# A change to a kernel

A Trainium2 kernel in Tile for eight cores. Each change is traced through the code before it is run; then its result is given, and at the end why.

## The inputs

From the reference program:

~~~python
D_MODEL = 1024
BATCH = 1
SEQ = 256
DEPTH = 2
PLE_DIM = 256
D_FF = 2816
DA_QK_DIM = 64
DA_V_DIM = 2 * DA_QK_DIM
DA_HEADS = (D_MODEL // 2) // DA_V_DIM
DA_WIDTH = DA_HEADS * DA_V_DIM
SSM_GROUP = 16
SSM_WIDTH = D_MODEL // 4
SSM_GROUPS = SSM_WIDTH // SSM_GROUP
SSM_STATE = 64
SA_HEAD_DIM = 64
SA_WIDTH = D_MODEL // 4
SA_HEADS = SA_WIDTH // SA_HEAD_DIM
IDX_HEADS = 8
IDX_DIM = 32
TOPK_MAX = 256
REL_BUCKETS = 32
REL_MAX_DIST = 128
N_ATT_HEADS = DA_HEADS + SA_HEADS
Q_BLOCK = 128
D_MIX = DA_WIDTH + SSM_WIDTH + SA_WIDTH
ALPHA = (2 * DEPTH) ** 0.25
BETA = (8 * DEPTH) ** -0.25
LN_EPS = 1e-5
IN_SIZES = (DA_HEADS * 2 * DA_QK_DIM, DA_HEADS * 2 * DA_QK_DIM, DA_HEADS * DA_V_DIM,
            SSM_WIDTH,
            SA_HEADS * SA_HEAD_DIM, SA_HEAD_DIM, SA_HEAD_DIM,
            IDX_HEADS * IDX_DIM, IDX_DIM, IDX_HEADS)
IN_COLS = sum(IN_SIZES)
kernel_name = "hybrid_diffattn_s5_dsa_macaron_deepnorm"
~~~

The reference program's inputs, by name, type and shape, before any split over the cores:

~~~text
x: bfloat16 [1, 256, 1024]
p: bfloat16 [2, 1, 256, 256]
rel_bias: bfloat16 [32, 8]
ffn1_w_gate: bfloat16 [2, 1024, 2816]
ffn1_w_up: bfloat16 [2, 1024, 2816]
ffn1_w_down: bfloat16 [2, 2816, 1024]
ln1_g: bfloat16 [2, 1024]
ln1_b: bfloat16 [2, 1024]
w_in: bfloat16 [2, 1024, 2472]
w_o: bfloat16 [2, 1024, 1024]
da_lam_q1: bfloat16 [2, 64]
da_lam_k1: bfloat16 [2, 64]
da_lam_q2: bfloat16 [2, 64]
da_lam_k2: bfloat16 [2, 64]
da_subln_g: bfloat16 [2, 128]
ssm_lam_re: bfloat16 [2, 16, 64]
ssm_lam_im: bfloat16 [2, 16, 64]
ssm_log_dt: bfloat16 [2, 16]
ssm_b_re: bfloat16 [2, 16, 64, 16]
ssm_b_im: bfloat16 [2, 16, 64, 16]
ssm_c_re: bfloat16 [2, 16, 16, 64]
ssm_c_im: bfloat16 [2, 16, 16, 64]
ssm_d: bfloat16 [2, 256]
ssm_w_glu: bfloat16 [2, 256, 256]
ln2_g: bfloat16 [2, 1024]
ln2_b: bfloat16 [2, 1024]
ffn2_w_gate: bfloat16 [2, 1024, 2816]
ffn2_w_up: bfloat16 [2, 1024, 2816]
ffn2_w_down: bfloat16 [2, 2816, 1024]
ple_w_proj: bfloat16 [2, 256, 1024]
ple_w_gate: bfloat16 [2, 1024, 1024]
ln3_g: bfloat16 [2, 1024]
ln3_b: bfloat16 [2, 1024]
~~~

## The kernel

This version passes the check below. Parts that the changes do not touch are left out, as marked.

~~~python
import math
import ml_dtypes
import numpy as np
from concourse import bass, mybir
BF = mybir.dt.bfloat16
F32 = mybir.dt.float32
AF = mybir.ActivationFunctionType
ALU = mybir.AluOpType
AX = mybir.AxisListType
GROUPS = [list(range(8))]
MESH = ("core_a", "core_b", "hbm")
DEPTH, D, SEQ, FS, OWN = 2, 1024, 256, 352, 32
ALPHA = (2 * DEPTH) ** 0.25
EPS = 1e-5
BIG = 1e30
HT = [(0, 128), (128, 128), (256, 96)]
TWO_PI = 6.283185
def input_shard_spec():
    col = (None, None, MESH)
    row = (None, MESH, None)
    return {
        "ffn1_w_gate": col, "ffn1_w_up": col, "ffn1_w_down": row,
        "ffn2_w_gate": col, "ffn2_w_up": col, "ffn2_w_down": row,
        "ple_w_proj": col, "ple_w_gate": col,
        "ssm_lam_re": row, "ssm_lam_im": row, "ssm_log_dt": (None, MESH),
        "ssm_b_re": (None, MESH, None, None), "ssm_b_im": (None, MESH, None, None),
        "ssm_c_re": (None, MESH, None, None), "ssm_c_im": (None, MESH, None, None),
        "ssm_d": (None, MESH),
    }
def _bucket(n):
    if n < 16:
        return n
    v = 16 + int(np.float32(np.log(np.float32(n) / np.float32(16))) / np.float32(math.log(8.0)) * np.float32(16))
    return min(v, 31)
# ... lines 35 to 57 left out
def kernel(tc, ins, outs):
# ... lines 59 to 62 left out
    with ExitStack() as st:
        E = st.enter_context
        cp = E(tc.sbuf_pool(name="cp", bufs=1))
        wp = E(tc.sbuf_pool(name="wp", bufs=1))
        ap_ = E(tc.sbuf_pool(name="act", bufs=1))
        dp = E(tc.tile_pool(name="dp", bufs=1, space=bass.MemoryType.DRAM))
        psA = E(tc.psum_pool(name="psA", bufs=8))
        ET = mybir.EngineType
        E(tc.manual_schedule(engines={ET.PE, ET.Activation, ET.DVE, ET.SP, ET.Pool}))
        T = nc.tensor
        V = nc.vector
        S = nc.scalar
        P = nc.gpsimd
        LD = nc.sync
        def big(name="pa"):
            return psA.tile([128, 512], F32, name="pa")
        def small(dt=F32):
            return psA.tile([128, 512 if dt == F32 else 1024], dt, name="pa")
        SYNC = mybir.DependencyInfo(mybir.DependencyClass.Sync, mybir.DependencyReason.DATA)
        def after(inst, anchor):
            tc.add_manual_dep(inst.ins, anchor.ins.name, SYNC, reason="pacing")
        junk = cp.tile([128, 8], F32, name="junk")
        V.memset(junk[:], 0.0)
        onec = cp.tile([128, 1], F32, name="onec")
        V.memset(onec[:], 1.0)
        mhalf = cp.tile([128, 1], F32, name="mhalf")
        V.memset(mhalf[:], -0.5)
        wrm = cp.tile([128, 512], BF, name="wrm")
        V.memset(wrm[:], 0.0)
        S.activation(junk[:, 0:1], junk[:, 1:2], AF.Exp)
        cst = cp.tile([128, 1152], BF, name="cst")
        kc = nc.inline_tensor(_constants(), name="kernel_consts")
        xt = cp.tile([128, 2, D], BF, name="xt")
# ... lines 96 to 99 left out
        sp16 = cp.tile([128, 3, 2], BF, name="sp16")
        def load_rates():
            for i, n in enumerate(["ssm_lam_re", "ssm_lam_im"]):
                LD.dma_start(out=sp16[:, i, :], in_=ins[n].rearrange("l g p -> (g p) l"), allow_slow_non_contiguous=True)
            ldt = ins["ssm_log_dt"]
            for g in range(2):
                LD.dma_start(out=sp16[64 * g:64 * g + 64, 2, :],
                             in_=bass.AP(ldt.tensor, ldt.offset + g, [[0, 64], [2, 2]]), allow_slow_non_contiguous=True)
        ident = cst[:, 0:128]
# ... lines 109 to 113 left out
        W = {}
        def make_loads(l):
            w = ins["w_in"][l].rearrange("(k p) f -> p k f", p=128)
            L = {}
            def add(key, name, shape, us, parts):
                def mk(i, part):
                    def go():
                        if (key, l) not in W or i == 0:
                            W[(key, l)] = wp.tile(shape, BF, name=name)
                        return part(W[(key, l)])
                    return go
                L[key] = [(mk(i, p), us) for i, p in enumerate(parts)]
# ... lines 126 to 162 left out
        def enqueue(l, items):
            queue.extend((l, k, i) for k, i in items)
        def issue(anchor):
            l, k, i = queue.pop(0)
            go, us = loads[l][k][i]
            d = go()
            if anchor is not None:
                after(d, anchor)
            return us
        credit = [0.0]
        def pump(anchor, us):
            credit[0] += us
            while queue and credit[0] > 0:
                credit[0] -= issue(anchor)
            if not queue:
                credit[0] = 0.0
        def enqueue_mix(l):
            enqueue(l, whole(l, "wsa") + whole(l, "wuk") + whole(l, "wkv") + whole(l, "wq")
                    + whole(l, "p16") + whole(l, "pp16") + whole(l, "wgl") + whole(l, "wo"))
        gate_anchor = [None]
        def wait_for(l, *keys):
            while any(q[0] == l and q[1] in keys for q in queue):
                issue(gate_anchor[0])
        enqueue(0, ffn_order(1))
        for i in range(7):
            issue(None)
            if i == 1:
                load_rates()
        LD.dma_start(out=cst[:, 128:1152], in_=kc[:, 128:1152])
        enqueue_mix(0)
        tio = cp.tile([128, 256], F32, name="tio")
        P.iota(tio[:], pattern=[[1, 256]], base=0, channel_multiplier=0, allow_small_or_imprecise_dtypes=True)
        for _ in range(4):
            issue(None)
        tab = cp.tile([33, 10], BF, name="tab")
        V.memset(tab[:], 0.0)
        V.memset(tab[32:33, :], 1.0)
        P.dma_start(out=tab[0:32, 0:8], in_=ins["rel_bias"])
        lamv = cp.tile([2, 4, 64], BF, name="lamv")
        for i, n in enumerate(["da_lam_q1", "da_lam_k1", "da_lam_q2", "da_lam_k2"]):
            P.dma_start(out=lamv[:, i], in_=ins[n])
        bb16 = cp.tile([128, 2, 2, 16], BF, name="bb16")
        for i, n in enumerate(["ssm_b_re", "ssm_b_im"]):
            P.dma_start(out=bb16[:, :, i, :], in_=ins[n].rearrange("l g p c -> (g p) l c"))
        cc16 = cp.tile([32, 2, 2, 64], BF, name="cc16")
        for i, n in enumerate(["ssm_c_re", "ssm_c_im"]):
            P.dma_start(out=cc16[:, :, i, :], in_=ins[n].rearrange("l g c p -> (g c) l p"))
        dsk16 = cp.tile([32, 2], BF, name="dsk16")
        P.dma_start(out=dsk16[:], in_=ins["ssm_d"].rearrange("l c -> c l"), allow_slow_non_contiguous=True)
        lnraw = cp.tile([128, 128], BF, name="lnraw")
# ... lines 213 to 215 left out
        subg = cp.tile([128, 2, 128], F32, name="subg")
        subr = cp.tile([128, 2, 128], BF, name="subr")
        sg = ins["da_subln_g"]
        P.dma_start(out=subr[:], in_=bass.AP(sg.tensor, sg.offset, [[0, 128], [128, 2], [1, 128]]))
        vpid = V.partition_id()
        def warm(rhs, n):
            pw = small()
            for _ in range(n):
                T.matmul(pw[:], lhsT=rhs[:, 0:128], rhs=rhs, start=True, stop=True)
        warm(wrm[:], 9)
        xg0 = [cp.tile([128, 8, 4, 32], BF, name=f"xg0{i}") for i in range(2)]
        for tt in range(2):
            for a in range(2):
# ... lines 229 to 233 left out
                if a == 0:
                    V.tensor_copy(ov, iv)
                else:
                    S.activation(ov, iv, AF.Copy)
        sp = cp.tile([128, 3, 2], F32, name="sp")
        V.tensor_copy(sp[:], sp16[:])
        lr, li_ = sp[:, 0, :], sp[:, 1, :]
        dt = cp.tile([128, 2], F32, name="dt")
        S.activation(dt[:], sp[:, 2, :], AF.Exp)
        lrd = cp.tile([128, 2], F32, name="lrd")
        V.tensor_tensor(lrd[:], lr, dt[:], ALU.mult)
        mag = cp.tile([128, 2], F32, name="mag")
        S.activation(mag[:], lrd[:], AF.Exp)
        S.activation(junk[:, 0:1], mag[:, 0:1], AF.Silu, scale=0.0)
        MAGIC = 12582912.0
        def frac_neg(o, i, tmp):
            V.tensor_scalar(tmp, i, MAGIC, None, ALU.add)
            V.tensor_scalar(tmp, tmp, MAGIC, None, ALU.subtract)
            V.tensor_tensor(o, tmp, i, ALU.subtract)
        cyc = cp.tile([128, 2], F32, name="cyc")
        V.tensor_tensor(cyc[:], li_, dt[:], ALU.mult)
        V.tensor_scalar(cyc[:], cyc[:], 1.0 / (2 * math.pi), None, ALU.mult)
        tmp2 = cp.tile([128, 2], F32, name="tmp2")
        fr = cp.tile([128, 2], F32, name="fr")
        frac_neg(fr[:], cyc[:], tmp2[:])
        V.tensor_scalar(fr[:], fr[:], -1.0, None, ALU.mult)
        cosT, sinT, magT, cosB, sinB = {}, {}, {}, {}, {}
        def prep_angles(l):
            ph = ap_.tile([128, 2, 256], F32, name="ee")
            V.tensor_scalar(ph[:, 0], tio[:], fr[:, l:l + 1], None, ALU.mult)
            V.tensor_scalar(ph[:, 1], ph[:, 0], 0.25, None, ALU.add)
            tm = ap_.tile([128, 2, 256], F32, name="bus")
            nf = ap_.tile([128, 2, 256], F32, name="r1")
            frac_neg(nf[:], ph[:], tm[:])
            sc = cp.tile([128, 2, 256], F32, name=f"sc{l}")
            S.activation(sc[:], nf[:], AF.Sin, scale=-TWO_PI)
            sinT[l] = sc[:, 0]
            cosT[l] = sc[:, 1]
            return sc
        def prep_rot(l, sc):
            mt = cp.tile([128, 256], F32, name=f"mt{l}")
            P.tensor_scalar(mt[:], tio[:], 0.0, mag[:, l:l + 1], ALU.mult, ALU.add)
            magT[l] = mt
            scb = cp.tile([128, 2, 256], BF, name=f"scb{l}")
            V.tensor_copy(scb[:], sc[:])
            sinB[l] = scb[:, 0]
            cosB[l] = scb[:, 1]
        sc0 = prep_angles(0)
        res0 = cp.tile([128, 8, 32], F32, name="res0")
        params = dict(bbT={}, cT={})
        def prep_ln():
            for a in range(2):
                V.tensor_copy(res0[:, 4 * a:4 * a + 4, :].unsqueeze(1), xg0[a][:, bass.ds(vpid, 1), :, :])
            pl = small(BF)
            T.transpose(pl[:, 0:128], lnraw[:], ident)
            lnp = cp.tile([128, 128], F32, name="lnp")
            V.tensor_copy(lnp[:], pl[:, 0:128])
            params["lnp"] = lnp
            pb = small()
            T.matmul(pb[0:10, :], lhsT=tab[:], rhs=onehot, start=True, stop=True)
            rev = cp.tile([10, 512], BF, name="rev")
            V.tensor_copy(rev[:], pb[0:10, :])
            rev_d = dp.tile([10, 512], BF, name="rev_d")
            LD.dma_start(out=rev_d[:], in_=rev[:])
            prep_rot(0, sc0)
            prep_ssm(0)
            params["rev_d"] = rev_d
        def load_ub():
            rev_d = params["rev_d"]
            ub = cp.tile([128, 3, 480], BF, name="ub")
            rd = rev_d[:]
            LD.dma_start(out=ub[0:64, 2, :], in_=bass.AP(rd.tensor, rd.offset + 31 + 4096, [[512, 2], [-1, 32], [1, 480]]))
            for i in range(2):
                LD.dma_start(out=ub[:, i, :], in_=bass.AP(rd.tensor, rd.offset + 31 + i * 2048, [[512, 4], [-1, 32], [1, 480]]))
            params["ub"] = ub
        lng = lambda i, l: params["lnp"][:, 16 * i + 8 * l:16 * i + 8 * l + 8]
        def prep_ssm(l):
            if l == 0:
                gm = cp.tile([32, 2], F32, name="gm")
# ... lines 313 to 317 left out
            q = cp.tile([128, 10], F32, name=f"q{l}")
# ... lines 319 to 331 left out
            bd = cp.tile([128, 2, 32], BF, name=f"bd{l}")
            P.memset(bd[:], 0.0)
            t16 = cp.tile([128, 4, 16], F32, name=f"t16{l}")
# ... lines 335 to 344 left out
            cb = cp.tile([32, 2, 2, 64], BF, name=f"cb{l}")
# ... lines 346 to 348 left out
        def prep_io(l):
            pt = small(BF)
            for i in range(2):
                T.transpose(pt[0:32, 128 * i:128 * i + 128], params[("bd", l)][:, i, :], ident)
            pt2 = small(BF)
            for i in range(2):
                T.transpose(pt2[:, 32 * i:32 * i + 32], params[("cb", l)][:, i].rearrange("p g d -> p (g d)"), cst[0:32, 0:32])
            bt = cp.tile([32, 2, 128], BF, name=f"bt{l}")
            V.tensor_copy(bt[:].rearrange("p a b -> p (a b)"), pt[0:32, 0:256])
            params["bbT"][l] = bt
            ct_ = cp.tile([128, 3, 32], BF, name=f"ct{l}")
            V.tensor_copy(ct_[:, 0], pt2[:, 0:32])
            V.tensor_scalar(ct_[:, 1:3].rearrange("p a b -> p (a b)"), pt2[:, 0:64], -1.0, None, ALU.mult)
            params["cT"][l] = ct_
        def prep_mix():
            ub = params["ub"]
            lamp = cp.tile([2, 2, 64], F32, name="lamp")
            V.tensor_tensor(lamp[:, 0], lamv[:, 0], lamv[:, 1], ALU.mult)
            V.tensor_tensor(lamp[:, 1], lamv[:, 2], lamv[:, 3], ALU.mult)
            lams = cp.tile([2, 2], F32, name="lams")
            V.tensor_reduce(lams[:], lamp[:], AX.X, ALU.add)
            lame = cp.tile([2, 2], F32, name="lame")
            S.activation(lame[:], lams[:], AF.Exp)
            dsk = cp.tile([32, 2], F32, name="dsk")
            V.tensor_copy(dsk[:], dsk16[:])
            dgs = cp.tile([32, 2, 32], BF, name="dgs")
            for l in range(2):
                V.tensor_scalar(dgs[:, l], cst[0:32, 0:32], dsk[:, l:l + 1], None, ALU.mult)
            prep_io(0)
            for l in range(2):
                li = 0.8 - 0.6 * math.exp(-0.3 * l)
                S.activation(subg[:, l], subr[:, l], AF.Copy, scale=(1.0 - li) * math.sqrt(128.0))
            lamr = cp.tile([2, 1], F32, name="lamr")
            lsel = cp.tile([2, 2], F32, name="lsel")
            V.tensor_tensor(lamr[:], lame[:, 0:1], lame[:, 1:2], ALU.subtract)
            V.tensor_copy(lsel[:], cst[0:2, 0:2])
            lo = cp.tile([2, 128], F32, name="lo")
            V.memset(lo[:], 1.0)
            V.tensor_scalar(lsel[:], lsel[:], lamr[:], None, ALU.mult)
            pb = small()
            T.matmul(pb[:, 0:2], lhsT=lo[:], rhs=lsel[:], start=True, stop=True)
            lam = cp.tile([128, 2], F32, name="lam")
            for l in range(2):
                li = 0.8 - 0.6 * math.exp(-0.3 * l)
                V.tensor_scalar(lam[:, l:l + 1], pb[:, l:l + 1], -1.0, -li, ALU.mult, ALU.add)
            nb = cp.tile([128, 2, 256], BF, name="nb")
            nbm = cp.tile([32, 256], BF, name="nbm")
            V.tensor_copy(nbm[:], ub[0:32, 2, bass.ds(224 - 32 * vpid, 256)])
            V.tensor_copy(nb[:], ub[:, 0:2, bass.ds(224 - 32 * vpid, 256)])
            params.update(dgs=dgs, lam=lam, nb=nb, nbm=nbm)
        def prep_ple(l):
            wait_for(l, "p16", "pp16")
            p16, pp16 = W[("p16", l)], W[("pp16", l)]
            pt = small(BF)
            for tt in range(2):
                for c in range(2):
                    T.transpose(pt[:, (2 * c + tt) * 128:(2 * c + tt + 1) * 128],
                                p16[:, tt, 128 * c:128 * c + 128], ident)
            pT = ap_.tile([128, 2, 256], BF, name="pT")
            S.activation(pT[:].rearrange("p a b -> p (a b)"), pt[:, 0:512], AF.Copy)
            return pT, pp16
        def ple_proj(pT, pp16):
            pj = small()
            for c in range(2):
                T.matmul(pj[:, 0:256], lhsT=pp16[:, c, :], rhs=pT[:, c, :], start=c == 0, stop=c == 1)
            pjs = cp.tile([128, 256], F32, name="pjs")
            S.activation(pjs[:], pj[:, 0:256], AF.Copy, scale=0.5)
            return pjs
        def exchange(send, recv, gather):
            pat = dict(repeat="R p j t -> S p R j t") if gather else dict(rearrange="R p S j t -> S p R j t")
            with tc.collective(replica_groups=GROUPS, shared_outs=[r[:] for r in recv], sems=len(send)) as cc:
                for i, (s, r) in enumerate(zip(send, recv)):
                    cc.remote_dma_broadcast_einops(r[:], s[:], remote_sem=cc.sems[i], **pat)
                    cc.wait_inc(cc.sems[i], 16, acquire=[r[:]])
        def ffn(xg, n, l, ple=None, post=None, fast=True):
# ... lines 424 to 427 left out
            sA = ap_.tile([128, 8, nA, 32], BF, name=f"sA{nA}")
            sB = ap_.tile([128, 8, 4, 32], BF, name="sB")
            hs = ap_.tile([128, 3, 256], BF, name="hs")
            pg = [[small() for _ in range(2)] for _ in range(3)]
            sils = [ap_.tile([128, 256], F32, name=f"sil{i}") for i in range(3)]
# ... lines 433 to 444 left out
            if ple is not None:
# ... lines 446 to 449 left out
                th = ap_.tile([128, 256], F32, name="th")
                S.activation(th[:], pz[:, 0:256], AF.Tanh, scale=0.5)
            pys = [small() for _ in range(2)]
            def down(j, i0, i1):
                for i in range(i0, i1):
                    s = HT[i][1]
                    mm = T.matmul(pys[j][:, 0:256], lhsT=wd[0:s, i, 128 * j:128 * j + 128], rhs=hs[0:s, i, :],
                                  start=i == 0, stop=i == 2)
                return mm
            def evac(j):
                dst = (sA if j < 4 else sB)[:, :, j % 4, :]
                src = pys[j][:, 0:256].rearrange("p (s t) -> p s t", s=8)
                if j % 2 == 0:
                    S.activation(dst, src, AF.Copy)
                else:
                    V.tensor_copy(dst, src)
# ... lines 466 to 480 left out
            rA = ap_.tile([128, 8, nA, 32], BF, name=f"rA{nA}")
            rB = ap_.tile([128, 8, 4, 32], BF, name="rB")
            exchange([sA, sB], [rA, rB], False)
            S.activation(junk[:, 1:2], junk[:, 3:4], AF.Sqrt, scale=0.0, bias=onec[:])
            if post is not None:
                post()
            zs = []
            for a, r in enumerate((rA, rB)):
                z = small()
                zv = z[:, 0:128].rearrange("p (j t) -> p j t", j=4)
                for s in range(8):
                    mm = T.matmul(zv, lhsT=ident, rhs=r[:, s, 0:4, :], start=s == 0, stop=(s == 7 and ple is None))
                if ple is not None:
                    T.matmul(zv, lhsT=ident, rhs=rA[:, 4 * a:4 * a + 4, 4, :], start=False, stop=True)
                zs.append(zv)
                if a == 0:
                    pump(mm, 3.2)
                    warm(wrm[:], 3)
            return zs
        def ln(zs, res, i, l, nxt, last=False, scaled=False):
            zf = ap_.tile([128, 8, 32], F32, name="zf")
            zb = ap_.tile([128, 8, 32], BF, name="zb")
            sq = ap_.tile([128, 8, 32], BF, name="sq")
            pm, pq = small(), small()
            for a in range(2):
                h = slice(4 * a, 4 * a + 4)
                if scaled:
                    V.tensor_tensor(zf[:, h], res[:, h], zs[a], ALU.add)
                else:
                    V.scalar_tensor_tensor(zf[:, h], res[:, h], ALPHA, zs[a], ALU.mult, ALU.add)
                S.activation(sq[:, h], zf[:, h], AF.Square)
                V.tensor_copy(zb[:, h], zf[:, h])
                for k in range(4 * a, 4 * a + 4):
                    T.matmul(pm[:, 0:32], lhsT=ones_d, rhs=zb[:, k, :], start=k == 0, stop=k == 7)
                for k in range(4 * a, 4 * a + 4):
                    T.matmul(pq[:, 0:32], lhsT=ones_d, rhs=sq[:, k, :], start=k == 0, stop=k == 7)
            m2 = ap_.tile([128, 32], F32, name="m2")
            mean = pm[:, 0:32]
            S.activation(m2[:], pm[:, 0:32], AF.Square)
            var = ap_.tile([128, 32], F32, name="var")
            V.scalar_tensor_tensor(var[:], pq[:, 0:32], EPS, m2[:], ALU.add, ALU.subtract)
            rs = ap_.tile([128, 32], F32, name="rs")
            S.activation(var[:], var[:], AF.Sqrt)
            bc = lambda v: v.unsqueeze(1).broadcast_to([128, 4, 32])
            gb = lambda v, h: v[:, h].unsqueeze(2).broadcast_to([128, 4, 32])
            g, b = lng(2 * i, l), lng(2 * i + 1, l)
            zc = ap_.tile([128, 8, 32], F32, name="zc")
            xn = ap_.tile([128, 8, 32], F32, name="xn")
            xa = [ap_.tile([128, 4, 32], BF, name=f"xa{a}") for a in range(2)]
            h0, h1 = slice(0, 4), slice(4, 8)
            V.tensor_tensor(zc[:, h0], zf[:, h0], bc(mean), ALU.subtract)
            V.tensor_tensor(zc[:, h1], zf[:, h1], bc(mean), ALU.subtract)
            V.tensor_tensor(zc[:, h0], zc[:, h0], gb(g, h0), ALU.mult)
            P.tensor_tensor(zc[:, h1], zc[:, h1], gb(g, h1), ALU.mult)
            V.reciprocal(rs[:], var[:])
            V.tensor_tensor(xn[:, h0], zc[:, h0], bc(rs[:]), ALU.mult)
            V.tensor_tensor(xa[0][:], xn[:, h0], gb(b, h0), ALU.add)
            V.tensor_tensor(xn[:, h1], zc[:, h1], bc(rs[:]), ALU.mult)
            gate_anchor[0] = V.tensor_tensor(xa[1][:], xn[:, h1], gb(b, h1), ALU.add)
            if last:
                return xa, None, None
            warm(wrm[:], 9 if nxt == AF.Exp else 13)
            xg = [ap_.tile([128, 8, 4, 32], BF, name=f"xg{a}") for a in range(2)]
            exchange(xa, xg, True)
            S.activation(junk[:, 1:2], var[:, 0:1], nxt, scale=0.0)
            resn = ap_.tile([128, 8, 32], F32, name="resn")
            V.tensor_tensor(resn[:], xn[:], b.unsqueeze(2).broadcast_to([128, 8, 32]), ALU.add)
            return xa, xg, resn
        def mixer(l, xa, xg, res):
            dgs, nlam, nb, nbm, bbT, cT = (params[k] for k in ("dgs", "lam", "nb", "nbm", "bbT", "cT"))
            own = lambda k: xa[k // 4][:, k % 4, :]
            allx = lambda k: xg[k // 4][:, :, k % 4, :]
            boost = 2.0 if l == 0 else 1.2
            wsa, wuk, wkv = W[("wsa", l)], W[("wuk", l)], W[("wkv", l)]
            pqi = small()
            for h in range(8):
# ... lines 557 to 559 left out
            qix = ap_.tile([64, 256], BF, name="qix")
            V.tensor_copy(qix[32:64, :], pqi[32:64, 0:256])
            pu = small()
            for a in range(2):
                for k in range(4 * a, 4 * a + 4):
                    mm = T.matmul(pu[:, 0:256], lhsT=wuk[:, k, :], rhs=allx(k), start=k == 0, stop=k == 7)
                pump(mm, 0.8 * boost)
            uk = ap_.tile([128, 256], BF, name="uk")
            S.activation(uk[:], pu[:, 0:256], AF.Copy)
            u16 = uk[0:32, :]
            pw = small()
            for k in range(8):
                for hh in range(4):
                    T.matmul(pw[32 * hh:32 * hh + 32, 0:2], lhsT=own(k),
                             rhs=wsa[:, k, 672:680].rearrange("p (j h) -> p h j", j=2)[:, hh, :],
                             start=k == 0, stop=k == 7, tile_position=(0, 32 * hh), skip_group_check=True)
            wi = ap_.tile([128, 2], F32, name="wi")
            V.tensor_scalar(wi[:], pw[:, 0:2], 0.0625, None, ALU.mult)
            wsel = ap_.tile([128, 2, 32], BF, name="wsel")
# ... lines 579 to 581 left out
            def keys(k0, k1):
                for k in range(k0, k1):
                    mm = T.matmul(pkl[0:64, 0:256], lhsT=wkv[:, k, 0:64], rhs=allx(k), start=k == 0, stop=k == 7)
                return mm
            keys(0, 2)
            rel = ap_.tile([128, 2, 256], BF, name="rel")
            pis = [small(), small()]
            for j in range(2):
                T.matmul(pis[j][:, 0:256], lhsT=qix[32:64, 128 * j:128 * j + 128], rhs=uk[32:64, :],
                         start=True, stop=True, tile_position=(32, 0))
            S.activation(rel[:, 0], pis[0][:, 0:256], AF.Relu)
            V.tensor_scalar(rel[:, 1], pis[1][:, 0:256], 0.0, None, ALU.max)
            pbu = big()
            for i in range(2):
                T.matmul(pbu[:, 256 * i:256 * i + 256], lhsT=bbT[l][:, i, :], rhs=u16, start=True, stop=True)
            bus = ap_.tile([128, 2, 256], BF, name="bus16")
            S.activation(bus[:].rearrange("p a b -> p (a b)"), pbu[:], AF.Copy)
            keys(2, 5)
            ptk = small()
            for j in range(2):
                T.matmul(ptk[0:32, 0:256], lhsT=wsel[:, j], rhs=rel[:, j], start=j == 0, stop=j == 1)
            mm = keys(5, 8)
            ksd = ap_.tile([64, 1, 256], BF, name="ksd")
            S.activation(ksd[:, 0], pkl[0:64, 0:256], AF.Copy)
            pump(mm, boost)
            pvl = small()
            for tt in range(2):
                for k in range(8):
                    for r in range(4):
                        mm = T.matmul(pvl[32 * r:32 * r + 32, 128 * tt:128 * tt + 128], lhsT=xg[k // 4][:, 4 * tt + r, k % 4, :],
                                      rhs=wkv[:, k, 64:192], start=k == 0, stop=k == 7, tile_position=(0, 32 * r),
                                      skip_group_check=True)
            pump(mm, boost)
            vsd = ap_.tile([128, 2, 64], BF, name="vsd")
            vsh = ap_.tile([128, 2, 64], BF, name="vsh")
            pvv = pvl[:, 0:256].rearrange("p (a b) -> p a b", a=2)
            S.activation(vsd[:], pvv[:, :, 0:64], AF.Copy)
            S.activation(vsh[:], pvv[:, :, 64:128], AF.Copy)
            ka = ap_.tile([64, 8, 1, 256], BF, name="ka")
            va = ap_.tile([128, 8, 2, 64], BF, name="va")
            exchange([ksd, vsd], [ka, va], True)
            work = [ap_.tile([32, 256], F32, name=f"work{i}") for i in range(2)]
            def top8(i, fill=None, fill2=None):
                m8 = ap_.tile([32, 8], F32, name=f"m8{i % 2}")
                V.max(m8[:], work[i % 2][:])
                if fill is not None:
                    fill()
                V.match_replace(work[(i + 1) % 2][:], m8[:], work[i % 2][:], -3e38)
                if fill2 is not None:
                    fill2()
            bcs = lambda a: a.unsqueeze(1).broadcast_to([128, 2, 256])
            r1 = ap_.tile([128, 2, 256], BF, name="r1b")
            r2 = ap_.tile([128, 2, 256], BF, name="r2b")
            wri = ap_.tile([128, 2, 256], BF, name="wri")
            zz = ap_.tile([128, 2, 256], BF, name="zz")
            o1 = ap_.tile([128, 2, 256], BF, name="o1")
            o2 = ap_.tile([128, 2, 256], BF, name="o2")
            scan = lambda i: V.tensor_tensor_scan(zz[:, i], magT[l][:], wri[:, i], 0.0, ALU.mult, ALU.add)
            V.tensor_tensor(work[0][:], ptk[0:32, 0:256], nbm[:], ALU.subtract)
            top8(0, lambda: V.tensor_tensor(r1[:], bus[:], bcs(cosB[l]), ALU.mult),
                 lambda: V.tensor_tensor(r2[:], bus[:], bcs(sinB[l]), ALU.mult))
            top8(1, lambda: V.tensor_tensor(wri[:, 0], r1[:, 0], r2[:, 1], ALU.add),
                 lambda: V.tensor_tensor(wri[:, 1], r1[:, 1], r2[:, 0], ALU.subtract))
            top8(2, lambda: scan(0), lambda: scan(1))
            P.tensor_tensor(o1[:], zz[:], bcs(cosB[l]), ALU.mult)
            top8(3, lambda: V.tensor_tensor(o2[:], zz[:], bcs(sinB[l]), ALU.mult))
            wait_for(l, "wq")
            wq = W[("wq", l)]
            pq = small()
# ... lines 651 to 653 left out
            qd = ap_.tile([64, 2, 128], BF, name="qd")
            for b in range(2):
                S.activation(qd[:, b], pq[64 * b:64 * b + 64, 0:128], AF.Copy, scale=-0.125)
            pqs = small()
            for h in range(4):
# ... lines 659 to 661 left out
            qs = ap_.tile([128, 128], BF, name="qs")
            S.activation(qs[64:128, :], pqs[64:128, 0:128], AF.Copy, scale=-0.125)
            psc = [small(), small()]
            for c in range(2):
                T.matmul(psc[c][:, 0:256], lhsT=ident, rhs=nb[:, 0, :], start=True, stop=False, skip_group_check=True)
                for h in range(4):
                    mm = T.matmul(psc[c][32 * h:32 * h + 32, 0:256], lhsT=qd[:, c, 32 * h:32 * h + 32],
                                  rhs=ka[:, 2 * h + c, 0, :], start=False, stop=True, tile_position=(0, 32 * h), skip_group_check=True)
            pump(mm, 1.5 * boost)
            ps2 = small()
            T.matmul(ps2[:, 0:256], lhsT=ident, rhs=nb[:, 1, :], start=True, stop=False, skip_group_check=True)
            for h in range(4):
                mm = T.matmul(ps2[32 * h:32 * h + 32, 0:256], lhsT=qs[64:128, 32 * h:32 * h + 32], rhs=uk[64:128, :],
                              start=False, stop=False, tile_position=(64, 32 * h), skip_group_check=True)
            pump(mm, boost)
            ple_t, ple_p = prep_ple(l)
            py = small()
            T.matmul(py[0:32, 0:256], lhsT=dgs[:, l], rhs=u16, start=True, stop=False)
            seq = [(1, o2[:, 1]), (2, o2[:, 0]), (0, o1[:, 0]), (2, o1[:, 1])]
            for i, (c, r) in enumerate(seq):
                mm = T.matmul(py[0:32, 0:256], lhsT=cT[l][:, c, :], rhs=r, start=False, stop=i == 3)
            pump(mm, 1.5 * boost)
            y = py[0:32, 0:256]
            mn = ap_.tile([128, 2], F32, name="mn")
            sm = ap_.tile([128, 2], F32, name="sm")
            ee = ap_.tile([128, 2, 256], F32, name="ee")
            y2 = ap_.tile([32, 256], F32, name="y2")
            ysd = ap_.tile([32, 8, 1, 32], BF, name="ysd")
            def least(c):
                V.tensor_reduce(mn[:, c:c + 1], psc[c][:, 0:256], AX.X, ALU.min)
            def expo(c):
                S.activation(ee[:, c], psc[c][:, 0:256], AF.Exp, scale=-1.0, bias=mn[:, c:c + 1],
                             accum_out=sm[:, c:c + 1])
            rc = ap_.tile([128, 2], F32, name="rc")
            aa = ap_.tile([128, 256], BF, name="aa")
            top8(4, lambda: least(0), lambda: least(1))
            expo(0)
            expo(1)
            def norm0():
                V.reciprocal(rc[:], sm[:])
                V.tensor_tensor(rc[:, 1:2], rc[:, 1:2], nlam[:, l:l + 1], ALU.mult)
            S.activation(y2[:], y, AF.Square, scale=math.sqrt(0.044715))
            top8(5, None, norm0)
            S.activation(ee[:, 0], ee[:, 0], AF.Copy, scale=rc[:, 0:1])
            top8(6, lambda: V.scalar_tensor_tensor(y2[:], y2[:], 1.0, y, ALU.add, ALU.mult),
                 lambda: V.scalar_tensor_tensor(aa[:], ee[:, 1], rc[:, 1:2], ee[:, 0], ALU.mult, ALU.add))
            S.activation(y2[:], y2[:], AF.Tanh, scale=math.sqrt(2.0 / math.pi))
            top8(7, lambda: V.scalar_tensor_tensor(ysd[:].rearrange("p a b c -> p (a b c)"), y2[:], 1.0, y, ALU.add, ALU.mult))
            yrv = ap_.tile([32, 8, 1, 32], BF, name="yrv")
            exchange([ysd], [yrv], False)
            pen = ap_.tile([32, 256], BF, name="pen")
            V.tensor_scalar(pen[:], work[0][:], -2e38, BIG, ALU.is_gt, ALU.mult)
            pat = small(BF)
            for c in range(2):
                T.transpose(pat[:, 128 * c:128 * c + 128], aa[:, 128 * c:128 * c + 128], ident)
            aT = ap_.tile([128, 2, 128], BF, name="aT")
            S.activation(aT[:].rearrange("p a b -> p (a b)"), pat[:, 0:256], AF.Copy)
            po = small()
            for h in range(4):
                for c in range(2):
                    mm = T.matmul(po[32 * h:32 * h + 32, 0:128], lhsT=aT[:, c, 32 * h:32 * h + 32],
                                  rhs=va[:, 2 * h:2 * h + 2, c, :], start=c == 0, stop=c == 1,
                                  tile_position=(0, 32 * h), skip_group_check=True)
            pump(mm, 1.2)
            osq = ap_.tile([128, 128], BF, name="osq")
            ms = ap_.tile([128, 1], F32, name="ms")
            S.activation(osq[:], po[:, 0:128], AF.Square, accum_out=ms[:])
            ors = ap_.tile([128, 1], F32, name="ors")
            V.tensor_scalar(ms[:], ms[:], 128.0 * EPS, None, ALU.add)
            P.tensor_tensor(ors[:], ms[:], mhalf[:], ALU.pow)
            T.matmul(ps2[:, 0:256], lhsT=tiled_i, rhs=pen[:], start=False, stop=True, skip_group_check=True)
            mn2 = ap_.tile([128, 1], F32, name="mn2")
            sm2 = ap_.tile([128, 1], F32, name="sm2")
            e2 = ap_.tile([128, 256], F32, name="e2")
            V.tensor_reduce(mn2[:], ps2[:, 0:256], AX.X, ALU.min)
            S.activation(e2[:], ps2[:, 0:256], AF.Exp, scale=-1.0, bias=mn2[:], accum_out=sm2[:])
            pyr = small()
            for s in range(8):
                T.matmul(pyr[32 * (s % 4):32 * (s % 4) + 32, 32 * (s // 4):32 * (s // 4) + 32], lhsT=cst[0:32, 1064:1096],
                         rhs=yrv[:, s, 0, :], start=True, stop=True, tile_position=(0, 32 * (s % 4)), skip_group_check=True)
            yl = ap_.tile([128, 2, 32], BF, name="yl")
            S.activation(yl[:].rearrange("p a b -> p (a b)"), pyr[:, 0:64], AF.Copy)
            yh = ap_.tile([128, 64], F32, name="yh")
            V.tensor_scalar(yh[:], pyr[:, 0:64], 0.5, None, ALU.mult)
            wait_for(l, "wgl")
            wgl = W[("wgl", l)]
            pzz = small()
            for c in range(2):
                for k in range(2):
                    T.matmul(pzz[:, 32 * c:32 * c + 32], lhsT=wgl[:, k, 128 * c:128 * c + 128], rhs=yl[:, k, :],
                             start=k == 0, stop=k == 1)
            ob = ap_.tile([128, 128], BF, name="ob")
            V.scalar_tensor_tensor(ob[:], po[:, 0:128], ors[:], subg[:, l, :], ALU.mult, ALU.mult)
            pod = small(BF)
            T.transpose(pod[:, 0:128], ob[:], ident)
            pr = ap_.tile([128, 256], BF, name="pr")
            V.reciprocal(sm2[:], sm2[:])
            V.tensor_scalar(pr[:], e2[:], sm2[:], None, ALU.mult)
            zg = ap_.tile([128, 64], F32, name="zg")
            S.activation(zg[:], pzz[:, 0:64], AF.Tanh, scale=0.5)
            oss = ap_.tile([128, 2, 32], BF, name="oss")
            P.tensor_tensor(zg[:], zg[:], yh[:], ALU.mult)
            P.tensor_tensor(oss[:].rearrange("p a b -> p (a b)"), zg[:], yh[:], ALU.add)
            oda = ap_.tile([128, 4, 32], BF, name="oda")
            V.tensor_copy(oda[:].rearrange("p a b -> p (a b)"), pod[:, 0:128])
            ppt = small(BF)
            for c in range(2):
                T.transpose(ppt[:, 128 * c:128 * c + 128], pr[:, 128 * c:128 * c + 128], ident)
            prT = ap_.tile([128, 2, 2, 2, 32], BF, name="prT")
            V.tensor_copy(prT[:].rearrange("p c a b q -> p (c a b q)"), ppt[:, 0:256])
            S.activation(junk[:, 2:3], junk[:, 3:4], AF.Sqrt, scale=0.0, bias=onec[:])
            wait_for(l, "wo")
            wo = W[("wo", l)]
            def project(z, a, chunks):
                for j in range(4):
                    for i, (k, r) in enumerate(chunks):
                        mm = T.matmul(z[:, 32 * j:32 * j + 32], lhsT=wo[:, k, 128 * (4 * a + j):128 * (4 * a + j) + 128],
                                      rhs=r, start=i == 0, stop=i == len(chunks) - 1)
                return z[:, 0:128].rearrange("p (j t) -> p j t", j=4), mm
            first = [(h, oda[:, h, :]) for h in range(4)] + [(4 + c, oss[:, c, :]) for c in range(2)]
            zr = ap_.tile([128, 8, 32], F32, name="zr")
            pos = small()
            for a in range(2):
                zd, mm = project(small(), a, first)
                h = slice(4 * a, 4 * a + 4)
                if a == 0:
# ... lines 788 to 791 left out
                    osa = ap_.tile([128, 2, 32], BF, name="osa")
# ... lines 793 to 828 left out
        fo = ap_.tile([128, 2, 128], BF, name="fo")
# ... lines 830 to 834 left out
        fg = ap_.tile([128, 8, 2, 128], BF, name="fg")
# ... lines 836 to 841 left out
~~~

## The check

Each version is built for the chip and then run in the instruction-level simulator with its race detector on. The run must end, and the outputs must be finite and agree with the reference within bounds. A version can fail by a data race, a semaphore race, a deadlock, NaN or inf, wrong values, a read of memory that it has not written, or a refusal by the build. The simulator fills memory that was never written with NaN and refuses most reads of bytes that still belong to an earlier tile. Tile gives a tile its slot at its first write; tiles of one tag take their slots in the order in which the code first writes them, while other ready work may be reordered; a deadlock over slots is found when the kernel is built.

## Change 1, to the kernel above

~~~diff
--- before.py
+++ after.py
@@ -180,6 +180,7 @@
             enqueue(l, whole(l, "wsa") + whole(l, "wuk") + whole(l, "wkv") + whole(l, "wq")
                     + whole(l, "p16") + whole(l, "pp16") + whole(l, "wgl") + whole(l, "wo"))
         gate_anchor = [None]
+        rest_anchor = [None]
         def wait_for(l, *keys):
             while any(q[0] == l and q[1] in keys for q in queue):
                 issue(gate_anchor[0])
@@ -244,6 +245,13 @@
         V.tensor_tensor(lrd[:], lr, dt[:], ALU.mult)
         mag = cp.tile([128, 2], F32, name="mag")
         S.activation(mag[:], lrd[:], AF.Exp)
+        lamp = cp.tile([2, 2, 64], F32, name="lamp")
+        V.tensor_tensor(lamp[:, 0], lamv[:, 0], lamv[:, 1], ALU.mult)
+        V.tensor_tensor(lamp[:, 1], lamv[:, 2], lamv[:, 3], ALU.mult)
+        lams = cp.tile([2, 2], F32, name="lams")
+        V.tensor_reduce(lams[:], lamp[:], AX.X, ALU.add)
+        lame = cp.tile([2, 2], F32, name="lame")
+        S.activation(lame[:], lams[:], AF.Exp)
         S.activation(junk[:, 0:1], mag[:, 0:1], AF.Silu, scale=0.0)
         MAGIC = 12582912.0
         def frac_neg(o, i, tmp):
@@ -279,6 +287,13 @@
             sinB[l] = scb[:, 0]
             cosB[l] = scb[:, 1]
         sc0 = prep_angles(0)
+        lamr = cp.tile([2, 1], F32, name="lamr")
+        lsel = cp.tile([2, 2], F32, name="lsel")
+        V.tensor_tensor(lamr[:], lame[:, 0:1], lame[:, 1:2], ALU.subtract)
+        V.tensor_copy(lsel[:], cst[0:2, 0:2])
+        lo = cp.tile([2, 128], F32, name="lo")
+        V.memset(lo[:], 1.0)
+        V.tensor_scalar(lsel[:], lsel[:], lamr[:], None, ALU.mult)
         res0 = cp.tile([128, 8, 32], F32, name="res0")
         params = dict(bbT={}, cT={})
         def prep_ln():
@@ -286,6 +301,12 @@
                 V.tensor_copy(res0[:, 4 * a:4 * a + 4, :].unsqueeze(1), xg0[a][:, bass.ds(vpid, 1), :, :])
             pl = small(BF)
             T.transpose(pl[:, 0:128], lnraw[:], ident)
+            pb = small()
+            T.matmul(pb[:, 0:2], lhsT=lo[:], rhs=lsel[:], start=True, stop=True)
+            lam = params["lam"] = cp.tile([128, 2], F32, name="lam")
+            for l in range(2):
+                li = 0.8 - 0.6 * math.exp(-0.3 * l)
+                V.tensor_scalar(lam[:, l:l + 1], pb[:, l:l + 1], -1.0, -li, ALU.mult, ALU.add)
             lnp = cp.tile([128, 128], F32, name="lnp")
             V.tensor_copy(lnp[:], pl[:, 0:128])
             params["lnp"] = lnp
@@ -362,13 +383,6 @@
             params["cT"][l] = ct_
         def prep_mix():
             ub = params["ub"]
-            lamp = cp.tile([2, 2, 64], F32, name="lamp")
-            V.tensor_tensor(lamp[:, 0], lamv[:, 0], lamv[:, 1], ALU.mult)
-            V.tensor_tensor(lamp[:, 1], lamv[:, 2], lamv[:, 3], ALU.mult)
-            lams = cp.tile([2, 2], F32, name="lams")
-            V.tensor_reduce(lams[:], lamp[:], AX.X, ALU.add)
-            lame = cp.tile([2, 2], F32, name="lame")
-            S.activation(lame[:], lams[:], AF.Exp)
             dsk = cp.tile([32, 2], F32, name="dsk")
             V.tensor_copy(dsk[:], dsk16[:])
             dgs = cp.tile([32, 2, 32], BF, name="dgs")
@@ -378,24 +392,11 @@
             for l in range(2):
                 li = 0.8 - 0.6 * math.exp(-0.3 * l)
                 S.activation(subg[:, l], subr[:, l], AF.Copy, scale=(1.0 - li) * math.sqrt(128.0))
-            lamr = cp.tile([2, 1], F32, name="lamr")
-            lsel = cp.tile([2, 2], F32, name="lsel")
-            V.tensor_tensor(lamr[:], lame[:, 0:1], lame[:, 1:2], ALU.subtract)
-            V.tensor_copy(lsel[:], cst[0:2, 0:2])
-            lo = cp.tile([2, 128], F32, name="lo")
-            V.memset(lo[:], 1.0)
-            V.tensor_scalar(lsel[:], lsel[:], lamr[:], None, ALU.mult)
-            pb = small()
-            T.matmul(pb[:, 0:2], lhsT=lo[:], rhs=lsel[:], start=True, stop=True)
-            lam = cp.tile([128, 2], F32, name="lam")
-            for l in range(2):
-                li = 0.8 - 0.6 * math.exp(-0.3 * l)
-                V.tensor_scalar(lam[:, l:l + 1], pb[:, l:l + 1], -1.0, -li, ALU.mult, ALU.add)
             nb = cp.tile([128, 2, 256], BF, name="nb")
             nbm = cp.tile([32, 256], BF, name="nbm")
             V.tensor_copy(nbm[:], ub[0:32, 2, bass.ds(224 - 32 * vpid, 256)])
             V.tensor_copy(nb[:], ub[:, 0:2, bass.ds(224 - 32 * vpid, 256)])
-            params.update(dgs=dgs, lam=lam, nb=nb, nbm=nbm)
+            params.update(dgs=dgs, nb=nb, nbm=nbm)
         def prep_ple(l):
             wait_for(l, "p16", "pp16")
             p16, pp16 = W[("p16", l)], W[("pp16", l)]
@@ -495,7 +496,7 @@
                 zs.append(zv)
                 if a == 0:
                     pump(mm, 3.2)
-                    warm(wrm[:], 3)
+                    warm(wrm[:], 0 if l == 0 and n == 1 else 3)
             return zs
         def ln(zs, res, i, l, nxt, last=False, scaled=False):
             zf = ap_.tile([128, 8, 32], F32, name="zf")
@@ -544,13 +545,13 @@
             exchange(xa, xg, True)
             S.activation(junk[:, 1:2], var[:, 0:1], nxt, scale=0.0)
             resn = ap_.tile([128, 8, 32], F32, name="resn")
-            V.tensor_tensor(resn[:], xn[:], b.unsqueeze(2).broadcast_to([128, 8, 32]), ALU.add)
+            rest_anchor[0] = V.tensor_tensor(resn[:], xn[:], b.unsqueeze(2).broadcast_to([128, 8, 32]), ALU.add)
             return xa, xg, resn
         def mixer(l, xa, xg, res):
             dgs, nlam, nb, nbm, bbT, cT = (params[k] for k in ("dgs", "lam", "nb", "nbm", "bbT", "cT"))
             own = lambda k: xa[k // 4][:, k % 4, :]
             allx = lambda k: xg[k // 4][:, :, k % 4, :]
-            boost = 2.0 if l == 0 else 1.2
+            pump(rest_anchor[0], 3.0)
             wsa, wuk, wkv = W[("wsa", l)], W[("wuk", l)], W[("wkv", l)]
             pqi = small()
             for h in range(8):
@@ -563,7 +564,6 @@
             for a in range(2):
                 for k in range(4 * a, 4 * a + 4):
                     mm = T.matmul(pu[:, 0:256], lhsT=wuk[:, k, :], rhs=allx(k), start=k == 0, stop=k == 7)
-                pump(mm, 0.8 * boost)
             uk = ap_.tile([128, 256], BF, name="uk")
             S.activation(uk[:], pu[:, 0:256], AF.Copy)
             u16 = uk[0:32, :]
@@ -603,7 +603,6 @@
             mm = keys(5, 8)
             ksd = ap_.tile([64, 1, 256], BF, name="ksd")
             S.activation(ksd[:, 0], pkl[0:64, 0:256], AF.Copy)
-            pump(mm, boost)
             pvl = small()
             for tt in range(2):
                 for k in range(8):
@@ -611,12 +610,11 @@
                         mm = T.matmul(pvl[32 * r:32 * r + 32, 128 * tt:128 * tt + 128], lhsT=xg[k // 4][:, 4 * tt + r, k % 4, :],
                                       rhs=wkv[:, k, 64:192], start=k == 0, stop=k == 7, tile_position=(0, 32 * r),
                                       skip_group_check=True)
-            pump(mm, boost)
             vsd = ap_.tile([128, 2, 64], BF, name="vsd")
             vsh = ap_.tile([128, 2, 64], BF, name="vsh")
             pvv = pvl[:, 0:256].rearrange("p (a b) -> p a b", a=2)
             S.activation(vsd[:], pvv[:, :, 0:64], AF.Copy)
-            S.activation(vsh[:], pvv[:, :, 64:128], AF.Copy)
+            pump(S.activation(vsh[:], pvv[:, :, 64:128], AF.Copy), 3.6)
             ka = ap_.tile([64, 8, 1, 256], BF, name="ka")
             va = ap_.tile([128, 8, 2, 64], BF, name="va")
             exchange([ksd, vsd], [ka, va], True)
@@ -643,8 +641,8 @@
             top8(1, lambda: V.tensor_tensor(wri[:, 0], r1[:, 0], r2[:, 1], ALU.add),
                  lambda: V.tensor_tensor(wri[:, 1], r1[:, 1], r2[:, 0], ALU.subtract))
             top8(2, lambda: scan(0), lambda: scan(1))
-            P.tensor_tensor(o1[:], zz[:], bcs(cosB[l]), ALU.mult)
-            top8(3, lambda: V.tensor_tensor(o2[:], zz[:], bcs(sinB[l]), ALU.mult))
+            for i in range(2):
+                P.tensor_tensor(o1[:, i], zz[:, i], cosB[l], ALU.mult)
             wait_for(l, "wq")
             wq = W[("wq", l)]
             pq = small()
@@ -667,20 +665,17 @@
                 for h in range(4):
                     mm = T.matmul(psc[c][32 * h:32 * h + 32, 0:256], lhsT=qd[:, c, 32 * h:32 * h + 32],
                                   rhs=ka[:, 2 * h + c, 0, :], start=False, stop=True, tile_position=(0, 32 * h), skip_group_check=True)
-            pump(mm, 1.5 * boost)
+            pump(mm, 2.6)
             ps2 = small()
             T.matmul(ps2[:, 0:256], lhsT=ident, rhs=nb[:, 1, :], start=True, stop=False, skip_group_check=True)
             for h in range(4):
                 mm = T.matmul(ps2[32 * h:32 * h + 32, 0:256], lhsT=qs[64:128, 32 * h:32 * h + 32], rhs=uk[64:128, :],
                               start=False, stop=False, tile_position=(64, 32 * h), skip_group_check=True)
-            pump(mm, boost)
-            ple_t, ple_p = prep_ple(l)
             py = small()
             T.matmul(py[0:32, 0:256], lhsT=dgs[:, l], rhs=u16, start=True, stop=False)
             seq = [(1, o2[:, 1]), (2, o2[:, 0]), (0, o1[:, 0]), (2, o1[:, 1])]
             for i, (c, r) in enumerate(seq):
                 mm = T.matmul(py[0:32, 0:256], lhsT=cT[l][:, c, :], rhs=r, start=False, stop=i == 3)
-            pump(mm, 1.5 * boost)
             y = py[0:32, 0:256]
             mn = ap_.tile([128, 2], F32, name="mn")
             sm = ap_.tile([128, 2], F32, name="sm")
@@ -694,19 +689,22 @@
                              accum_out=sm[:, c:c + 1])
             rc = ap_.tile([128, 2], F32, name="rc")
             aa = ap_.tile([128, 256], BF, name="aa")
-            top8(4, lambda: least(0), lambda: least(1))
+            top8(3, lambda: V.tensor_tensor(o2[:], zz[:], bcs(sinB[l]), ALU.mult), lambda: least(0))
+            top8(4, lambda: least(1))
             expo(0)
             expo(1)
+            S.activation(y2[:], y, AF.Square, scale=math.sqrt(0.044715))
             def norm0():
                 V.reciprocal(rc[:], sm[:])
                 V.tensor_tensor(rc[:, 1:2], rc[:, 1:2], nlam[:, l:l + 1], ALU.mult)
-            S.activation(y2[:], y, AF.Square, scale=math.sqrt(0.044715))
             top8(5, None, norm0)
             S.activation(ee[:, 0], ee[:, 0], AF.Copy, scale=rc[:, 0:1])
-            top8(6, lambda: V.scalar_tensor_tensor(y2[:], y2[:], 1.0, y, ALU.add, ALU.mult),
-                 lambda: V.scalar_tensor_tensor(aa[:], ee[:, 1], rc[:, 1:2], ee[:, 0], ALU.mult, ALU.add))
+            V.scalar_tensor_tensor(y2[:], y2[:], 1.0, y, ALU.add, ALU.mult)
             S.activation(y2[:], y2[:], AF.Tanh, scale=math.sqrt(2.0 / math.pi))
-            top8(7, lambda: V.scalar_tensor_tensor(ysd[:].rearrange("p a b c -> p (a b c)"), y2[:], 1.0, y, ALU.add, ALU.mult))
+            ple_t, ple_p = prep_ple(l)
+            top8(6, lambda: V.scalar_tensor_tensor(aa[:], ee[:, 1], rc[:, 1:2], ee[:, 0], ALU.mult, ALU.add),
+                 lambda: V.scalar_tensor_tensor(ysd[:].rearrange("p a b c -> p (a b c)"), y2[:], 1.0, y, ALU.add, ALU.mult))
+            top8(7)
             yrv = ap_.tile([32, 8, 1, 32], BF, name="yrv")
             exchange([ysd], [yrv], False)
             pen = ap_.tile([32, 256], BF, name="pen")
@@ -722,7 +720,6 @@
                     mm = T.matmul(po[32 * h:32 * h + 32, 0:128], lhsT=aT[:, c, 32 * h:32 * h + 32],
                                   rhs=va[:, 2 * h:2 * h + 2, c, :], start=c == 0, stop=c == 1,
                                   tile_position=(0, 32 * h), skip_group_check=True)
-            pump(mm, 1.2)
             osq = ap_.tile([128, 128], BF, name="osq")
             ms = ap_.tile([128, 1], F32, name="ms")
             S.activation(osq[:], po[:, 0:128], AF.Square, accum_out=ms[:])
@@ -734,15 +731,21 @@
             sm2 = ap_.tile([128, 1], F32, name="sm2")
             e2 = ap_.tile([128, 256], F32, name="e2")
             V.tensor_reduce(mn2[:], ps2[:, 0:256], AX.X, ALU.min)
+            ob = ap_.tile([128, 128], BF, name="ob")
+            V.scalar_tensor_tensor(ob[:], po[:, 0:128], ors[:], subg[:, l, :], ALU.mult, ALU.mult)
+            pod = small(BF)
+            T.transpose(pod[:, 0:128], ob[:], ident)
+            oda = ap_.tile([128, 4, 32], BF, name="oda")
+            V.tensor_copy(oda[:].rearrange("p a b -> p (a b)"), pod[:, 0:128])
             S.activation(e2[:], ps2[:, 0:256], AF.Exp, scale=-1.0, bias=mn2[:], accum_out=sm2[:])
             pyr = small()
             for s in range(8):
                 T.matmul(pyr[32 * (s % 4):32 * (s % 4) + 32, 32 * (s // 4):32 * (s // 4) + 32], lhsT=cst[0:32, 1064:1096],
                          rhs=yrv[:, s, 0, :], start=True, stop=True, tile_position=(0, 32 * (s % 4)), skip_group_check=True)
             yl = ap_.tile([128, 2, 32], BF, name="yl")
-            S.activation(yl[:].rearrange("p a b -> p (a b)"), pyr[:, 0:64], AF.Copy)
+            pump(S.activation(yl[:].rearrange("p a b -> p (a b)"), pyr[:, 0:64], AF.Copy), 3.0)
             yh = ap_.tile([128, 64], F32, name="yh")
-            V.tensor_scalar(yh[:], pyr[:, 0:64], 0.5, None, ALU.mult)
+            S.activation(yh[:], pyr[:, 0:64], AF.Copy, scale=0.5)
             wait_for(l, "wgl")
             wgl = W[("wgl", l)]
             pzz = small()
@@ -750,10 +753,6 @@
                 for k in range(2):
                     T.matmul(pzz[:, 32 * c:32 * c + 32], lhsT=wgl[:, k, 128 * c:128 * c + 128], rhs=yl[:, k, :],
                              start=k == 0, stop=k == 1)
-            ob = ap_.tile([128, 128], BF, name="ob")
-            V.scalar_tensor_tensor(ob[:], po[:, 0:128], ors[:], subg[:, l, :], ALU.mult, ALU.mult)
-            pod = small(BF)
-            T.transpose(pod[:, 0:128], ob[:], ident)
             pr = ap_.tile([128, 256], BF, name="pr")
             V.reciprocal(sm2[:], sm2[:])
             V.tensor_scalar(pr[:], e2[:], sm2[:], None, ALU.mult)
@@ -762,8 +761,6 @@
             oss = ap_.tile([128, 2, 32], BF, name="oss")
             P.tensor_tensor(zg[:], zg[:], yh[:], ALU.mult)
             P.tensor_tensor(oss[:].rearrange("p a b -> p (a b)"), zg[:], yh[:], ALU.add)
-            oda = ap_.tile([128, 4, 32], BF, name="oda")
-            V.tensor_copy(oda[:].rearrange("p a b -> p (a b)"), pod[:, 0:128])
             ppt = small(BF)
             for c in range(2):
                 T.transpose(ppt[:, 128 * c:128 * c + 128], pr[:, 128 * c:128 * c + 128], ident)
~~~

### Trace

1. The diff, in order.
 - `rest_anchor` is a new one-element list, later set to the `resn` add.
 - `lamp`, `lams`, `lame`, `lamr`, `lsel`, `lo` (pool `cp`) move from `prep_mix` to the setup code. The matmul into `pb` and the `lam` evacuation move to `prep_ln`, and `lam` is now stored through `params["lam"]`.
 - `warm` runs 0 matmuls in the first FFN of layer 0.
 - `mixer` drops `boost` and most `pump` calls. New pumps are anchored on `resn`, the `vsh` copy and the `yl` copy; the pump on the second `psc` group stays, with 2.6 in place of `1.5 * boost`.
 - `o1` is formed per half on Pool. `top8(3, ...)`, which writes `o2`, leaves its place before `wait_for(l, "wq")` and reappears after the `py` matmuls, carrying `least(0)`.
 - `top8(4)`, `top8(6)` and `top8(7)` change their fills. `prep_ple` moves after the second Tanh.
 - `ob`, `pod`, `oda` move before the `e2` exponential. `yh` moves from Vector to Scalar.

2. Lambda setup. `lamv` is filled by four `P.dma_start` calls written before the moved `lamp` products, so the write precedes the read under the same name. `lame` is `[2, 2]`, and `lamr` takes column 0 minus column 1. `lsel` copies `cst[0:2, 0:2]`, a part of `ident = cst[:, 0:128]`. The printed load covers only columns 128 to 1151; the load of the first 128 is among the left-out lines. That load's position is therefore not decided here.

3. Does the moved `pb` matmul have legal operands and a reader in time? `lhsT=lo[:]` is `[2, 128]`, `rhs=lsel[:]` is `[2, 2]`, and the output is `[128, 2]` fp32, 8 bytes per partition in one bank. The two `V.tensor_scalar` evacuations follow before `pb` is rebound to the one-hot product. The first tile's readers are already recorded, so rebinding the Python name loses nothing. `params["lam"]` is set in `prep_ln`, which also sets `params["rev_d"]` needed by `load_ub`, whose `ub` is needed by `prep_mix`. `params.update(dgs=..., nb=..., nbm=...)` does not erase `lam`.

4. `warm(wrm[:], 0)` calls `small()` and writes nothing. A tile takes its slot at its first write, so this one takes none of the eight `pa` slots.

5. Pumps. `rest_anchor[0]` is set by every `ln` that is not last; `mixer` receives `xg` and `res`, which only such an `ln` returns. The anchor `vsh` is a Scalar instruction and has an `.ins` like the others. What the queue holds at each new pump depends partly on `make_loads` and other left-out lines, so slot reuse among weight tiles is not decided by the print. `boost` has no remaining use in the printed lines.

6. The scan outputs and `o1`. The two `scan` calls in `top8(2)` write `zz[:, 0]` and `zz[:, 1]`. The new loop runs with i=0 and i=1: `P.tensor_tensor(o1[:, i], zz[:, i], cosB[l], ALU.mult)`. Each operand is `[128, 256]` bf16 in SBUF, legal for Pool, which may not touch PSUM. Both halves of `o1` are written before the `py` matmuls in the text. This closes for `o1`.

7. Who writes `o2` before its first read? Its declaration `o2 = ap_.tile([128, 2, 256], BF, name="o2")` writes nothing. Before the change the sole write was `top8(3, lambda: V.tensor_tensor(o2[:], zz[:], bcs(sinB[l]), ALU.mult))`, ahead of `wait_for(l, "wq")`. That line is now deleted there. The next lines written are `pq`, `qd`, `pqs`, `qs`, `psc`, `ps2`, then `py`:
 - `T.matmul(py[0:32, 0:256], lhsT=dgs[:, l], rhs=u16, start=True, stop=False)`
 - `seq = [(1, o2[:, 1]), (2, o2[:, 0]), (0, o1[:, 0]), (2, o1[:, 1])]`
 - trip i=0: rhs is `o2[:, 1]`; trip i=1: rhs is `o2[:, 0]`; trips 2 and 3 read `o1`.
 The write comes only afterwards, in `top8(3, lambda: V.tensor_tensor(o2[:], ...), lambda: least(0))`.

8. Could the lambda run earlier than its text? `top8` calls `fill()` inside its own body, after `V.max`, so the write is traced when `top8(3, ...)` is called. Could the `py` loop be deferred? It is plain Python, traced where it stands, and no function wraps it. In the left-out stretch after `pq` (the printed gap of three lines around the `pq` matmuls and again around `pqs`) the context shows query projections; no printed line writes `o2` there.

9. Could dependency tracking repair it? Dependencies come from the access history: a read depends on writes traced before it. The read of `o2` has none before it, and the later Vector write only gains a write-after-read edge. The matmul is thus ordered before the producer, on every schedule, and PE is under `manual_schedule` as well. In layer 0 `o2` is the only tile of its name, with bufs=1, so no earlier tile supplies stale finite data under that name. The tile has not even been given a slot when it is first read. In layer 1 the call makes a new `o2` tile with the same inversion.

10. The remaining reorderings. `top8` parity holds: i=3 reads `work[1]` and writes `work[0]`, i=4 reads `work[0]`, and i=7 ends in `work[0]`, which `pen` reads. `least(0)` and `least(1)` follow the `psc` matmuls, and both precede their `expo`. `norm0` reads `sm` after both exponentials. `y2` goes Square on Scalar, multiply on Vector, Tanh on Scalar, then `ysd`, each written after its input.

11. `prep_ple` writes a PSUM tile and `pT`. At that point `ps2`, `py` and the new `pt` are the printed tiles still to be read, three of eight slots, and its Scalar copy drains `pt` without waiting for anything later on Vector.

12. The early `ob` reads `po`, `ors` and `subg`; `ors` was written on Pool just above. `pod` is transposed before `pyr`, and neither `ob` nor `ors` depends on `pyr`, so no cycle appears. `yh` on Scalar reads PSUM and writes SBUF fp32, which the Trainium skill allows for that engine; `yl` and `yh` now read the bank from one engine.

13. Weighing: the one certain fault is step 7. The first two accumulating matmuls into `py` consume `o2` before any instruction has written it. It is met in the first mixer, on every schedule. Its natural form is a read of unwritten tile memory, stopped at build or in simulation; NaN through `py` into `ysd` would be the next symptom if the read were let through. The open points of steps 2 and 5 rest on left-out lines and rank below it. The forecast is a failure by reading memory not yet written.

Verdict before the run: it reads memory that it has not written, or goes out of bounds (chance of passing: 3 in 100).

### Result

The version read memory that it had not written, or went out of bounds.

~~~text
concourse.bass_interp.WorkerFailure: Worker process crashed during simulation: 1 (exit code 1), 2 (exit code 1), 3 (exit code 1), 4 (exit code 1), 5 (exit code 1), 6 (exit code 1), 7 (exit code 1), 8 (exit code 1)
Worker 1 raised RuntimeError: Attempt to read data for sbuf tensor o2_787 (id: 109) accessed memory that's uninitialized
(The other workers' errors are in this exception's `raised`, and on stderr.)
~~~

## Trying a fix

Step 7 found this fault: `o2_787` in the message is the `o2` tile that the `py` matmuls read before `top8(3, ...)` writes it. A repair must put the write first; moving the `py` block below that call keeps `o2` as its fill, beside `least(0)`.

~~~diff
--- before.py
+++ after.py
@@ -672,10 +672,4 @@
                 mm = T.matmul(ps2[32 * h:32 * h + 32, 0:256], lhsT=qs[64:128, 32 * h:32 * h + 32], rhs=uk[64:128, :],
                               start=False, stop=False, tile_position=(64, 32 * h), skip_group_check=True)
-            py = small()
-            T.matmul(py[0:32, 0:256], lhsT=dgs[:, l], rhs=u16, start=True, stop=False)
-            seq = [(1, o2[:, 1]), (2, o2[:, 0]), (0, o1[:, 0]), (2, o1[:, 1])]
-            for i, (c, r) in enumerate(seq):
-                mm = T.matmul(py[0:32, 0:256], lhsT=cT[l][:, c, :], rhs=r, start=False, stop=i == 3)
-            y = py[0:32, 0:256]
             mn = ap_.tile([128, 2], F32, name="mn")
             sm = ap_.tile([128, 2], F32, name="sm")
@@ -691,4 +685,10 @@
             aa = ap_.tile([128, 256], BF, name="aa")
             top8(3, lambda: V.tensor_tensor(o2[:], zz[:], bcs(sinB[l]), ALU.mult), lambda: least(0))
+            py = small()
+            T.matmul(py[0:32, 0:256], lhsT=dgs[:, l], rhs=u16, start=True, stop=False)
+            seq = [(1, o2[:, 1]), (2, o2[:, 0]), (0, o1[:, 0]), (2, o1[:, 1])]
+            for i, (c, r) in enumerate(seq):
+                mm = T.matmul(py[0:32, 0:256], lhsT=cT[l][:, c, :], rhs=r, start=False, stop=i == 3)
+            y = py[0:32, 0:256]
             top8(4, lambda: least(1))
             expo(0)
~~~

Both halves of `o2` are now written before the matmuls that read them, in each layer. No other PSUM tile is first written between the old and new places, so the slot order of `pa` stays. `y` is still bound before its first use, and `least(0)` waits only for earlier `psc` matmuls. The remaining risk is a fault hidden so far, chiefly the moved pumps, whose queue and weight slots rest on left-out lines. Chance of passing: 83 in 100.

The patched version passed the check.

The run confirms that the order of write and reads was the fault; the patched version was not run on a chip. It cures the fault and gives up no part of the change: each engine keeps its traced order. "`least(0)` waits only for earlier `psc` matmuls" is too narrow: in layer 1 its write of `mn` also follows layer 0's `expo` reads. Writing `o2` on its own before `py = small()` would do too.

## Why change 1 failed

The rule is Tile's, and the message bears it out: dependencies follow the order of the traced accesses, so a read with no earlier write waits for no producer. Before the change, the fill in `top8(3, ...)` stood ahead of `wait_for(l, "wq")`, and so ahead of every read of its tile.

A chip would be harmed too, by the code: the matmuls would accumulate whatever bytes lay there into `py`, and from there into `y` and `ysd`. Not run.

The trace in hindsight. Step 7 decided it by finding both reads in `seq` ahead of the moved write; steps 8 and 9 ruled out deferral and a repairing dependency.

Step 11 holds in the order of the text: the last reads of `ptk`, `psc[0]` and `psc[1]` stand before `prep_ple`, so `ps2`, `py` and the new `pt` are the printed tiles still to be read. The patch does not alter that count, and the verdict does not rest on it. Step 1 misnames one place: the Tanh on `y2`, after which `prep_ple` now stands, is the first of the two printed in `mixer`, not the second.

Steps 2 and 5 left doubts on left-out lines: the load of `cst` columns 0 to 127 and the queue at each new pump. The patch touches neither, and the patched version passed, so both are settled for the simulator.

To carry over. When a filler callback that holds a tile's only write moves later among unrolled Python calls, find every read of that tile between the old place and the new one.
